# A change to a kernel

A Trainium2 kernel in Tile for eight cores. Each change is traced through the code before it is run; then its result is given, and at the end why.

## The inputs

From the reference program:

~~~python
D_MODEL = 2048
BATCH = 1
SEQ = 512
DEPTH = 1
GRID_W = 64
NA_HEADS = 16
NA_HEAD_DIM = 64
NA_WIDTH = NA_HEADS * NA_HEAD_DIM
NA_WIN_ROWS = 8
NA_WIN_COLS = 16
NA_QBLOCK_COLS = 16
NA_KBLOCK_COLS = NA_QBLOCK_COLS + NA_WIN_COLS
ML_HEADS = 4
ML_HEAD_DIM = 256
ML_WIDTH = ML_HEADS * ML_HEAD_DIM
ML_CHUNK = 128
CONV_WIDTH = 3
D_FF = 5504
LN_EPS = 1e-5
NEG_BIG = -1e30
DEEPNORM_ALPHA = (2 * DEPTH) ** 0.25
DEEPNORM_BETA = (8 * DEPTH) ** -0.25
IN_SIZES = (3 * NA_WIDTH, ML_WIDTH, ML_WIDTH, ML_WIDTH, ML_WIDTH, 4 * ML_HEADS, 2 * D_MODEL)
IN_WIDTH = sum(IN_SIZES)
IN_SPLIT_POINTS = tuple(int(v) for v in np.cumsum(IN_SIZES)[:-1])
kernel_name = "hybrid_natten_mlstm_convglu_deepnorm"
_drawn_inputs = setup_float32
def setup_float32(seed: int = 0) -> dict:
    key = jax.random.key(0)
    ks = jax.random.split(key, 20)
    f32 = jnp.float32
    nrm = lambda k, shape, sc: jax.random.normal(k, shape, f32) * sc
    L = DEPTH
    return {
        "x": nrm(ks[0], (BATCH, SEQ, D_MODEL), 1.0),
        "w_in": nrm(ks[1], (L, D_MODEL, IN_WIDTH), D_MODEL ** -0.5),
        "na_rpb": nrm(ks[2], (L, NA_HEADS, 2 * NA_WIN_ROWS - 1, 2 * NA_WIN_COLS - 1), 0.1),
        "ml_conv_w": nrm(ks[3], (L, CONV_WIDTH, 2 * ML_WIDTH), CONV_WIDTH ** -0.5),
        "ml_conv_b": nrm(ks[4], (L, 2 * ML_WIDTH), 0.02),
        "ml_igate_b": nrm(ks[5], (L, 2 * ML_HEADS), 0.1),
        "ml_fgate_b": jnp.linspace(3.0, 6.0, 2 * ML_HEADS, dtype=f32)[None, :] + nrm(ks[6], (L, 2 * ML_HEADS), 0.1),
        "ml_norm_w": 1.0 + nrm(ks[7], (L, ML_WIDTH), 0.1),
        "w_branch_na": nrm(ks[8], (L, NA_WIDTH, D_MODEL), NA_WIDTH ** -0.5),
        "w_branch_ml": nrm(ks[9], (L, ML_WIDTH, D_MODEL), ML_WIDTH ** -0.5),
        "w_out": nrm(ks[10], (L, D_MODEL, D_MODEL), D_MODEL ** -0.5 * DEEPNORM_BETA),
        "ln1_g": 1.0 + nrm(ks[11], (L, D_MODEL), 0.1),
        "ln1_b": nrm(ks[12], (L, D_MODEL), 0.02),
        "ffn_w_up": nrm(ks[13], (L, D_MODEL, 2 * D_FF), D_MODEL ** -0.5),
        "ffn_conv_w": nrm(ks[14], (L, CONV_WIDTH, D_FF), CONV_WIDTH ** -0.5),
        "ffn_conv_b": nrm(ks[15], (L, D_FF), 0.02),
        "ffn_w_down": nrm(ks[16], (L, D_FF, D_MODEL), D_FF ** -0.5 * DEEPNORM_BETA),
        "ln2_g": 1.0 + nrm(ks[17], (L, D_MODEL), 0.1),
        "ln2_b": nrm(ks[18], (L, D_MODEL), 0.02),
    }
def setup_float32(seed=0):
    import zlib
    import numpy as np
    out = dict(_drawn_inputs(seed))
    spreads = {}
    factors = {'na_rpb': 8.0,
     'ml_conv_b': 8.0,
     'ml_igate_b': 46.005,
     'ml_norm_w': 3.755,
     'ln1_b': 2.775,
     'ffn_conv_b': 8.0,
     'ln2_b': 2.856}
    for name, (base, spread) in spreads.items():
        noise = np.random.default_rng([zlib.crc32(name.encode()), seed]).standard_normal(out[name].shape)
        drawn = base * np.exp(spread * noise) if base else spread * noise
        out[name] = __import__('jax').numpy.asarray(drawn.astype(out[name].dtype))
    for name, factor in factors.items():
        out[name] = (out[name] * factor).astype(out[name].dtype)
    return out
def setup_inputs():
    return {k: jnp.asarray(v).astype(jnp.bfloat16) for k, v in setup_float32(0).items()}
~~~

## The kernel

This version passes the check below.

~~~python
import concourse.bass as bass
from concourse import mybir
from concourse.libnrt import PhysicalAddress
from concourse.kernels.custom_comms.operand import DstId, remote_transfer
from concourse.kernels.custom_comms.subchip_allgather import plan
BF = mybir.dt.bfloat16
F32 = mybir.dt.float32
A = mybir.ActivationFunctionType
OP = mybir.AluOpType
X = mybir.AxisListType.X
ds = bass.ds
GROUPS = [list(range(8))]
ALPHA = 2.0 ** 0.25
EPS = 1e-5
NEG = -1e30
def input_shard_spec():
    C = ("core_a", "core_b", "hbm")
    return {
        "na_rpb": (None, C, None, None),
        "w_branch_na": (None, None, C),
        "w_branch_ml": (None, None, C),
        "w_out": (None, C, None),
        "ffn_conv_w": (None, None, C),
        "ffn_conv_b": (None, C),
        "ffn_w_down": (None, C, None),
    }
def kernel(tc, ins, outs):
    nc = tc.nc
    V, S, G, T, SP = nc.vector, nc.scalar, nc.gpsimd, nc.tensor, nc.sync
    from contextlib import ExitStack
    ctx = ExitStack()
    with ctx:
        ET = mybir.EngineType
        ctx.enter_context(tc.manual_schedule(engines={ET.PE, ET.SP, ET.DVE, ET.Activation}))
        wp = ctx.enter_context(tc.sbuf_pool(name="wp", bufs=1))
        ps = ctx.enter_context(tc.psum_pool(name="ps", bufs=6))
        ptp = ctx.enter_context(tc.psum_pool(name="pt", bufs=2))
        dp = ctx.enter_context(tc.tile_pool(name="dr", bufs=1, space=bass.MemoryType.DRAM))
        def mm_tile(shape, dt=F32):
            return ps.tile(shape, dt, name="mm", tag="mm")
        def tp_tile(shape, dt=F32):
            return ptp.tile(shape, dt, name="tp", tag="tp")
        def after(later, earlier):
            tc.add_manual_dep(later.ins, earlier.ins.name,
                              mybir.DependencyInfo(mybir.DependencyClass.Sync, mybir.DependencyReason.DATA), reason="pace")
        sent = []
        def hold(nm):
            if sent:
                tc.hold_ready_signals(GROUPS, sent[-1], stream=nm)
        pair_plan = plan(2, 0)
        assert pair_plan == plan(2, 1)
        def pair_gather(dst, src, nm):
            with tc.collective(replica_groups=GROUPS, shared_outs=[dst[:]], sems=1, stream=nm) as cc:
                for arm in tc.SwitchCoreId([ET.Pool], n=128):
                    me = pair_plan[arm.pa.phys]
                    cc.remote_dma_fused([
                        remote_transfer(dst_ids=[DstId(rid=to.rid, pnc=to.pnc)], dma_engine_mask=w.engines,
                                        remote_sem=cc.sems[0].sem, src=src, dst=dst[:, me.rank])
                        for w in me.writes for to in [PhysicalAddress.from_phys(w.dst)]])
                cc.wait_inc(cc.sems[0], 16, acquire=[dst[:]])
        wz = wp.tile([128, 512], BF, name="wz")
        V.memset(wz[:].bitcast(F32), 0.0)
        wz2 = wp.tile([1, 2], BF, name="wz2")
        identf = wp.tile([128, 128], F32, name="identf")
        V.memset(identf[:], 0.0)
        G.affine_select(out=identf[:], in_=identf[:], pattern=[[-1, 128]], compare_op=OP.not_equal, fill=1.0, base=0, channel_multiplier=1)
        identb = wp.tile([128, 128], BF, name="identb")
        idc = V.tensor_copy(identb[:], identf[:])
        x_d = ins["x"][0]
        xr = wp.tile([128, 4, 2048], BF, name="xr", tag="bigA")
        xv = x_d.rearrange("(c p) d -> p c d", p=128)
        for a, b in ((0, 256), (256, 512), (512, 1024), (1024, 1536), (1536, 2048)):
            if a == 0:
                x_ld = []
            x_ld.append(S.dma_start(out=xr[:, :, a:b], in_=xv[:, :, a:b]))
            if a == 1024:
                after(x_ld[-1], idc)
        pid = SP.partition_id()
        win = ins["w_in"][0].rearrange("(k p) n -> p k n", p=128)
        w_qk = wp.tile([128, 16, 256], BF, name="w_qk", tag="w8")
        qkcol = 3072 + 256 * (pid // 2) + 1024 * (pid % 2)
        rows = wp.tile([34, 128], BF, name="rows")
        G.memset(rows[:], 0.0)
        chbase = 256 * (pid // 2) + 1024 * (pid % 2)
        for a, b in ((0, 4), (4, 10)):
            SP.dma_start(out=w_qk[:, a:b], in_=win[:, a:b, ds(qkcol, 256)])
        SP.dma_start(out=rows[0:6, :], in_=ins["ml_conv_w"][0].rearrange("i n -> i n")[:, ds(chbase, 256)].rearrange("i (j p) -> i j p", p=128))
        SP.dma_start(out=rows[6:8, :], in_=ins["ml_conv_b"][0:1, ds(chbase, 256)].rearrange("o (j p) -> (o j) p", p=128))
        SP.dma_start(out=w_qk[:, 10:16], in_=win[:, 10:16, ds(qkcol, 256)])
        w_vg = wp.tile([128, 16, 132], BF, name="w_vg", tag="w4")
        flying, gate = [], []
        def load(out, in_):
            ld = SP.dma_start(out=out, in_=in_)
            if gate:
                after(ld, gate.pop())
            if len(flying) >= 3:
                after(ld, flying[-3])
            flying.append(ld)
            return ld
        gate.append(x_ld[3])
        load(w_vg[:, :, 0:128], win[:, :, ds(5120 + pid * 128, 128)])
        w_g16 = wp.tile([128, 16, 16], BF, name="w_g16")
        SP.dma_start(out=w_g16[:], in_=win[:, :, 7168:7184])
        gb16 = wp.tile([1, 16], BF, name="gb16")
        SP.dma_start(out=gb16[:, 0:8], in_=ins["ml_igate_b"][0:1, :])
        SP.dma_start(out=gb16[:, 8:16], in_=ins["ml_fgate_b"][0:1, :])
        w_na = wp.tile([128, 3, 16, 128], BF, name="w_na", tag="w12")
        w_o = wp.tile([128, 16, 256], BF, name="w_o", tag="wo8")
        def load_na(n):
            for i in range(2):
                load(w_na[:, n, 8 * i:8 * i + 8], win[:, 8 * i:8 * i + 8, ds(n * 1024 + pid * 128, 128)])
        load_na(1)
        load_na(0)
        zp = wp.tile([1, 64], BF, name="zp")
        G.memset(zp[:], 0.0)
        rpd = dp.tile([1, 992], BF, name="rpd")
        G.dma_start(out=rpd[:, 0:16], in_=zp[:, 0:16])
        G.dma_start(out=rpd[:, 946:992], in_=zp[:, 0:46])
        G.dma_start(out=rpd[:, 16:946], in_=ins["na_rpb"][0].rearrange("h a b -> (h a b)").rearrange("(o n) -> o n", o=1))
        m16 = wp.tile([16, 3, 32], BF, name="m16")
        G.memset(m16[:], 0.0)
        G.affine_select(out=m16[:, 0], in_=m16[:, 0], pattern=[[1, 32]], compare_op=OP.is_ge, fill=NEG, base=-7, channel_multiplier=1)
        G.affine_select(out=m16[:, 0, 16:32], in_=m16[:, 0, 16:32], pattern=[[-1, 16]], compare_op=OP.is_gt, fill=NEG, base=15 + 8 - 16, channel_multiplier=-1)
        G.affine_select(out=m16[:, 1], in_=m16[:, 1], pattern=[[1, 32]], compare_op=OP.is_ge, fill=NEG, base=-15, channel_multiplier=1)
        G.affine_select(out=m16[:, 1], in_=m16[:, 1], pattern=[[-1, 32]], compare_op=OP.is_gt, fill=NEG, base=15 + 16, channel_multiplier=-1)
        G.affine_select(out=m16[:, 2, 0:16], in_=m16[:, 2, 0:16], pattern=[[1, 16]], compare_op=OP.is_ge, fill=NEG, base=-15 - 8, channel_multiplier=1)
        G.affine_select(out=m16[:, 2], in_=m16[:, 2], pattern=[[-1, 32]], compare_op=OP.is_gt, fill=NEG, base=15 + 24, channel_multiplier=-1)
        Tb = wp.tile([16, 3, 30, 32], BF, name="Tb", tag="t12")
        for pat in range(3):
            src = bass.AP(tensor=rpd[:].tensor, offset=rpd[:].offset + 16 - 8 * pat, ap=[[1, 16], [31, 30], [1, 32]])
            G.dma_start(out=Tb[:, pat], in_=src)
        iflip = wp.tile([128, 128], BF, name="iflip")
        G.memset(iflip[:], 0.0)
        G.affine_select(out=iflip[:], in_=iflip[:], pattern=[[1, 128]], compare_op=OP.not_equal, fill=1.0, base=-127, channel_multiplier=1)
        onesf = wp.tile([128, 128], F32, name="onesf")
        V.memset(onesf[:], 1.0)
        onesb = wp.tile([1, 128], BF, name="onesb")
        V.memset(onesb[:], 1.0)
        tri = wp.tile([128, 2, 128], F32, name="tri")
        G.affine_select(out=tri[:, 0], in_=onesf[:], pattern=[[1, 128]], compare_op=OP.is_ge, fill=0.0, base=0, channel_multiplier=-1)
        G.affine_select(out=tri[:, 1], in_=onesf[:], pattern=[[-1, 128]], compare_op=OP.is_ge, fill=0.0, base=0, channel_multiplier=1)
        bigm = wp.tile([128, 2, 4, 512], BF, name="bigm", tag="br8")
        G.memset(bigm[:].bitcast(F32), 0.0)
        G.affine_select(out=bigm[:, 0], in_=bigm[:, 0], pattern=[[-128, 4], [1, 512]], compare_op=OP.is_ge, fill=1e30, base=0, channel_multiplier=-1)
        G.affine_select(out=bigm[:, 1], in_=bigm[:, 1], pattern=[[128, 4], [-1, 512]], compare_op=OP.is_ge, fill=1e30, base=0, channel_multiplier=1)
        mhalf = wp.tile([128, 4], F32, name="mhalf")
        V.memset(mhalf[:], -0.5)
        vpid = V.partition_id()
        par = vpid % 2
        head = vpid // 2
        xT = wp.tile([128, 16, 512], BF, name="xT", tag="bigB")
        qk_ps = [mm_tile([128, 512]) for _ in range(2)]
        gbrow = wp.tile([1, 132], BF, name="gbrow")
        def gate_cols():
            V.tensor_copy(w_vg[:, :, 128:132].rearrange("p k (a o) -> p k a o", o=1),
                          w_g16[:].rearrange("p k (a h) -> p k a h", h=4)[:, :, :, ds(head, 1)])
            V.memset(gbrow[:], 0.0)
            V.tensor_copy(gbrow[:, 128:132].rearrange("p (a o) -> p a o", o=1),
                          gb16[:].rearrange("p (a h) -> p a h", h=4)[:, :, ds(head, 1)])
        def qk_mm(k):
            for j in range(2):
                T.matmul(qk_ps[j][:], w_qk[:, k, j * 128:(j + 1) * 128], xT[:, k], start=(k == 0), stop=(k == 15))
        wps = mm_tile([128, 512])
        def warm(n):
            for _ in range(n):
                T.matmul(wps[:], wz[:, 0:128], wz[:], start=True, stop=True)
        warm(6)
        ppid = T.partition_id()
        AHEAD = 6
        for k in range(16 + AHEAD):
            if k < 16:
                pt = tp_tile([128, 512], BF)
                for c in range(4):
                    T.transpose(pt[:, c * 128:(c + 1) * 128], xr[:, c, k * 128:(k + 1) * 128], identb[:])
                if k % 2 == 0 or k < 5:
                    V.tensor_copy(xT[:, k], pt[:])
                else:
                    S.copy(xT[:, k], pt[:])
            if k < 2:
                warm(1)
            if AHEAD <= k < 15 + AHEAD:
                qk_mm(k - AHEAD)
        gate_cols()
        for pat in range(3):
            V.tensor_tensor(Tb[:, pat], Tb[:, pat], m16[:, pat:pat + 1].broadcast_to([16, 30, 32]), OP.add)
        Td = dp.tile([16, 6, 480], BF, name="Td")
        SP.dma_start(out=Td[:], in_=Tb[:].rearrange("q a (h d) k -> q (a h) (d k)", h=2))
        load_na(2)
        Ball = wp.tile([128, 6, 256], BF, name="Ball")
        SP.dma_start(out=Ball[:], in_=bass.AP(tensor=Td[:].tensor, offset=Td[:].offset, ap=[[32, 8], [2880, 16], [480, 6], [1, 256]]))
        for i in range(2):
            load(w_o[:, 8 * i:8 * i + 8], win[:, 8 * i:8 * i + 8, ds(6144 + 256 * (pid // 2), 256)])
        for i in range(3):
            SP.dma_start(out=rows[8 + 6 * i:13 + 6 * i, :], in_=ins["ffn_conv_w"][0, i:i + 1, 0:640].rearrange("o (j p) -> (o j) p", p=128))
            SP.dma_start(out=rows[13 + 6 * i:14 + 6 * i, 0:48], in_=ins["ffn_conv_w"][0, i:i + 1, 640:688])
        SP.dma_start(out=rows[26:31, :], in_=ins["ffn_conv_b"][0:1, 0:640].rearrange("o (j p) -> (o j) p", p=128))
        SP.dma_start(out=rows[31:32, 0:48], in_=ins["ffn_conv_b"][0:1, 640:688])
        SP.dma_start(out=rows[32:34, :], in_=ins["ml_norm_w"][0:1, ds(256 * (pid // 2), 256)].rearrange("o (j p) -> (o j) p", p=128))
        cprm_ps = tp_tile([128, 8], BF)
        T.transpose(cprm_ps[:], rows[0:8, :], identb[0:8, 0:8])
        cprm = wp.tile([128, 8], F32, name="cprm")
        V.tensor_copy(cprm[:], cprm_ps[:])
        qk_mm(15)
        mx_ctx = ExitStack()
        mx = mx_ctx.enter_context(tc.sbuf_pool(name="mx", bufs=1))
        qk_s = mx.tile([128, 3, 512], BF, name="qk_s")
        v_s = qk_s[:, 2].rearrange("p (c d) -> p c d", d=128)
        cvs = mx.tile([128, 2, 512], F32, name="cvs", tag="c4", bufs=2)
        for j in range(2):
            S.activation(cvs[:, j], qk_ps[j][:], A.Identity, bias=cprm[:, 6 + j:7 + j], scale=cprm[:, 2 + j:3 + j])
        th_ = mx.tile([128, 2, 512], F32, name="th_", tag="c4", bufs=2)
        for j in range(2):
            V.scalar_tensor_tensor(cvs[:, j, 1:512], qk_ps[j][:, 0:511], cprm[:, 0 + j:1 + j], cvs[:, j, 1:512], OP.mult, OP.add)
            V.scalar_tensor_tensor(cvs[:, j, 0:511], qk_ps[j][:, 1:512], cprm[:, 4 + j:5 + j], cvs[:, j, 0:511], OP.mult, OP.add)
            S.activation(th_[:, j], cvs[:, j], A.Tanh, scale=0.5)
        for j in range(2):
            V.scalar_tensor_tensor(qk_s[:, j], th_[:, j], 1.0, cvs[:, j], OP.add, OP.mult)
        gt = mx.tile([128, 4, 4], F32, name="gt")
        for c in range(4):
            pv = mm_tile([128, 132])
            for k in range(16):
                T.matmul(pv[:], xT[:, k, c * 128:(c + 1) * 128], w_vg[:, k], start=(k == 0), stop=False)
            T.matmul(pv[:], onesb[:], gbrow[:], start=False, stop=True)
            S.copy(v_s[:, c], pv[:, 0:128])
            V.tensor_copy(gt[:, :, c], pv[:, 128:132])
        qkp = mx.tile([128, 2, 1536], BF, name="qkp")
        pair_gather(qkp, qk_s[:].rearrange("p j t -> p (j t)"), "qkv")
        w_mg = wp.tile([128, 2, 16, 256], BF, name="w_mg", tag="w16")
        for n in range(2):
            for i in range(2):
                load(w_mg[:, n, 8 * i:8 * i + 8], win[:, 8 * i:8 * i + 8, ds(7184 + 2048 * n + pid * 256, 256)])
        wup = ins["ffn_w_up"][0].rearrange("(k p) n -> p k n", p=128)
        w_up = wp.tile([128, 16, 2, 640], BF, name="w_up")
        def load_up(n, i):
            for h in (4 * i, 4 * i + 2):
                load(w_up[:, h:h + 2, n], wup[:, h:h + 2, ds(5504 * n + pid * 688, 640)])
        load_up(0, 0)
        load_up(0, 1)
        w_rm = wp.tile([128, 16, 128], BF, name="w_rm", tag="w4")
        V.memset(w_rm[:].bitcast(F32), 0.0)
        w_br = wp.tile([128, 2, 8, 256], BF, name="w_br", tag="br8")
        load(w_br[:, 0], ins["w_branch_na"][0].rearrange("(k p) n -> p k n", p=128))
        load(w_br[:, 1], ins["w_branch_ml"][0].rearrange("(k p) n -> p k n", p=128))
        load_up(0, 2)
        load_up(0, 3)
        xres = wp.tile([128, 4, 256], BF, name="xres")
        xq = x_d.rearrange("(q r) (c f) -> q c r f", q=4, c=8)
        for q in range(4):
            SP.dma_start(out=xres[:, q], in_=xq[q][:, ds(pid * 16, 16), :])
        for n in range(2):
            load(w_rm[:, :, 64 * n:64 * n + 48], wup[:, :, ds(5504 * n + pid * 688 + 640, 48)])
        lnv = wp.tile([128, 4, 256], BF, name="lnv")
        for i, nm in enumerate(("ln1_g", "ln1_b", "ln2_g", "ln2_b")):
            v = ins[nm][0]
            SP.dma_start(out=lnv[:, i], in_=bass.AP(tensor=v.tensor, offset=v.offset, ap=[[256, 8], [0, 16], [1, 256]]))
        w_db = wp.tile([128, 2, 2048], BF, name="w_db", tag="w8")
        wdn = ins["ffn_w_down"][0]
        az = mx.tile([128, 2, 4], F32, name="az")
        V.scalar_tensor_tensor(az[:], gt[:, 2:4], -1.0, gt[:, 2:4], OP.mult, OP.max)
        S.activation(az[:], az[:], A.Exp, scale=-1.0)
        S.activation(az[:], az[:], A.Ln, bias=1.0)
        lf = mx.tile([128, 2, 4], F32, name="lf")
        V.scalar_tensor_tensor(lf[:], gt[:, 2:4], 0.0, az[:], OP.min, OP.subtract)
        cs = mx.tile([128, 2, 4], F32, name="cs")
        V.memset(cs[:], 0.0)
        zer = mx.tile([128, 4], F32, name="zer")
        V.memset(zer[:], 0.0)
        V.tensor_tensor_scan(cs[:, 0, 1:4], lf[:, 0, 0:3], zer[:, 0:3], 0.0, OP.add, OP.add)
        V.tensor_tensor_scan(cs[:, 1, 0:3][:, ::-1], lf[:, 1, 1:4][:, ::-1], zer[:, 0:3], 0.0, OP.add, OP.add)
        kst = [0, 8, 24, 32]
        qn = mx.tile([128, 4, 8, 16], BF, name="qn")
        kn = mx.tile([128, 512], BF, name="kn")
        vn = mx.tile([128, 4, 8, 32], BF, name="vn")
        def na_mm(pn, n, ks):
            for k in ks:
                T.matmul(pn[:], w_na[:, n, k], xT[:, k], start=(k == 0), stop=(k == 15))
        pk = mm_tile([128, 512])
        na_mm(pk, 1, range(16))
        bp = tp_tile([128, 2, 4])
        for d in range(2):
            T.matmul(bp[:, d], tri[:, d], lf[:, d], start=True, stop=False)
            T.matmul(bp[:, d], onesf[:], cs[:, d], start=False, stop=True)
        bc = mx.tile([128, 2, 4], F32, name="bc")
        V.tensor_copy(bc[:], bp[:])
        av = mx.tile([128, 2, 4], F32, name="av")
        V.tensor_tensor(av[:], gt[:, 0:2], bc[:], OP.subtract)
        V.tensor_copy(kn[:], pk[:])
        mb = mx.tile([128, 2, 512], F32, name="mb", tag="c4", bufs=2)
        mbh = mx.tile([128, 2, 256], F32, name="mbh")
        dw = mx.tile([128, 2, 4, 256], F32, name="dw")
        lo = mx.tile([128, 1], F32, name="lo")
        V.memset(lo[:], -3e38)
        pq = mm_tile([128, 512])
        na_mm(pq, 0, range(5))
        for d in range(2):
            pa = mm_tile([128, 512])
            for i in range(4):
                T.matmul(pa[:, i * 128:(i + 1) * 128], av[:, d, i:i + 1].broadcast_to([128, 128]), identf[:], start=True, stop=True)
            if d == 0:
                V.tensor_tensor_scan(mb[:, d], pa[:], lo[:].broadcast_to([128, 512]), -3e38, OP.max, OP.max)
            else:
                V.tensor_tensor_scan(mb[:, d, ::-1], pa[:, ::-1], lo[:].broadcast_to([128, 512]), -3e38, OP.max, OP.max)
        V.tensor_copy(mbh[:], mb[:, :, ds(par * 256, 256)])
        v2 = mx.tile([128, 4, 257], BF, name="v2")
        V.memset(v2[:, :, 256:257], 1.0)
        for r in range(2):
            S.copy(v2[:, :, r * 128:(r + 1) * 128], qkp[:, r, 1024:1536].rearrange("p (c d) -> p c d", d=128))
        for d in range(2):
            mk = mx.tile([128, 4, 256], F32, name="mk", tag="c4", bufs=2)
            V.tensor_tensor(mk[:], mbh[:, d:d + 1].broadcast_to([128, 4, 256]), bigm[:, d, :, ds(par * 256, 256)], OP.add)
            for i in range(4):
                S.activation(dw[:, d, i], mk[:, i], A.Exp, bias=av[:, d, i:i + 1], scale=-1.0)
        na_mm(pq, 0, range(5, 16))
        S.activation(qn[:].rearrange("p j r c -> p r j c"), pq[:].rearrange("p (r j c) -> p r j c", j=4, c=16), A.Copy, scale=0.125)
        pw = mx.tile([128, 2, 4, 256], BF, name="pw", tag="c4", bufs=2)
        sp_ = [mm_tile([128, 2, 256]) for _ in range(2)]
        for i in range(4):
            for j in range(2):
                T.matmul(sp_[i // 2][:, i % 2], qkp[:, 1, j * 512 + i * 128:j * 512 + (i + 1) * 128], qkp[:, 0, ds((ppid % 2) * 256 + j * 512, 256)], start=(j == 0), stop=(j == 1))
        for d in range(2):
            for ii in range(2):
                V.scalar_tensor_tensor(pw[:, d, 2 * ii:2 * ii + 2], sp_[ii][:], 1.0 / 64.0, dw[:, d, 2 * ii:2 * ii + 2], OP.mult, OP.mult)
        mc = tp_tile([128, 2, 2])
        for d in range(2):
            for u in range(2):
                T.matmul(mc[:, d, u:u + 1], mbh[0:1, d, u * 128:(u + 1) * 128], identf[0:1, 0:1], start=True, stop=True)
        emt = mx.tile([128, 2, 2], F32, name="emt")
        V.tensor_tensor(emt[:], mc[:], bc[:, :, ds(par * 2, 2)], OP.add)
        S.activation(emt[:], emt[:], A.Exp, scale=-1.0)
        pv_ = mm_tile([128, 512])
        na_mm(pv_, 2, range(8))
        ysend = wp.tile([128, 2, 512], BF, name="ysend")
        vb = mx.tile([128, 4, 2, 128], BF, name="vb")
        kgrid = kn[:].rearrange("p (r c) -> p r c", c=64)
        sps = {}
        def na_scores(jp):
            for h in range(2):
                sps[jp, h] = mm_tile([128, 2, 256])
            for jj in range(2):
                j = jp * 2 + jj
                for h in range(2):
                    T.matmul(sps[jp, h][:, jj], qn[64 * h:64 * h + 64, j].rearrange("p r c -> p (r c)"),
                             kgrid[64 * h:64 * h + 64, :, kst[j]:kst[j] + 32], start=True, stop=False)
                pat = (0, 1, 1, 2)[j]
                for h in range(2):
                    T.matmul(sps[jp, h][:, jj], iflip[:], Ball[:, pat * 2 + h], start=False, stop=True)
        pes, sms = {}, {}
        def na_exp(jp, h):
            nm = mx.tile([128, 2], F32, name="nm", bufs=2)
            V.tensor_reduce(nm[:], sps[jp, h][:], axis=X, op=OP.max, negate=True)
            sm = sms[jp, h] = mx.tile([128, 2], F32, name="sm", bufs=4)
            pe = pes[jp, h] = mx.tile([128, 2, 256], BF, name="pe", bufs=4)
            for jj in range(2):
                S.activation(pe[:, jj], sps[jp, h][:, jj], A.Exp, bias=nm[:, jj:jj + 1], accum_out=sm[:, jj:jj + 1])
        def na_div(jp, h):
            sm, pe = sms[jp, h], pes[jp, h]
            V.reciprocal(sm[:], sm[:])
            for jj in range(2):
                if h == 0:
                    V.tensor_scalar(pe[:, jj], pe[:, jj], sm[:, jj:jj + 1], None, OP.mult)
                else:
                    S.activation(pe[:, jj], pe[:, jj], A.Copy, scale=sm[:, jj:jj + 1])
        def na_pv(jp, h):
            pt = tp_tile([128, 4, 128], BF)
            for jj in range(2):
                for hf in range(2):
                    T.transpose(pt[:, jj * 2 + hf], pes[jp, h][:, jj, hf * 128:(hf + 1) * 128], identb[:])
            pT = mx.tile([128, 4, 128], BF, name="pT", bufs=2)
            V.tensor_copy(pT[:], pt[:])
            return pT
        def na_out(jp, h, pT):
            for jj in range(2):
                j = jp * 2 + jj
                for hf in range(2):
                    T.matmul(po[64 * h:64 * h + 64, j], vb[:, j, hf, 64 * h:64 * h + 64], pT[:, jj * 2 + hf], start=(hf == 0), stop=(hf == 1))
        hns, mvs = [], []
        def ml_out(u):
            pn = [mm_tile([128, 257]) for _ in range(2)]
            for d in range(2):
                for i in range(4):
                    T.matmul(pn[d][:], pw[:, d, i, u * 128:(u + 1) * 128], v2[:, i], start=(i == 0), stop=(i == 3))
            den = mx.tile([128, 2], F32, name="den", bufs=2)
            for d in range(2):
                V.scalar_tensor_tensor(den[:, d:d + 1], pn[d][:, 256:257], -1.0, emt[:, d, u:u + 1], OP.mult, OP.max)
            for d in range(2):
                V.tensor_tensor(den[:, d:d + 1], pn[d][:, 256:257], den[:, d:d + 1], OP.max)
            V.reciprocal(den[:], den[:])
            h1 = mx.tile([128, 256], F32, name="h1", bufs=2)
            S.activation(h1[:], pn[0][:, 0:256], A.Copy, scale=den[:, 0:1])
            hh = mx.tile([128, 256], F32, name="hh", bufs=2)
            V.scalar_tensor_tensor(hh[:], pn[1][:, 0:256], den[:, 1:2], h1[:], OP.mult, OP.add)
            s6 = mx.tile([128, 6], F32, name="s6", bufs=2)
            V.bn_stats(s6[:], hh[:])
            mv = mx.tile([128, 2], F32, name="mvh", bufs=2)
            V.bn_aggr(mv[:], s6[:])
            V.tensor_scalar(mv[:, 1:2], mv[:, 1:2], EPS, None, OP.add)
            G.tensor_tensor(mv[:, 1:2], mv[:, 1:2], mhalf[:, 0:1], OP.pow)
            mvs.append((hh, mv))
        ml_out(0)
        ml_out(1)
        na_scores(0)
        hh, mv = mvs[0]
        for u in range(2):
            hns.append(mx.tile([128, 256], BF, name="hn", bufs=2))
        V.tensor_scalar(hns[0][:], hh[:], mv[:, 0:1], mv[:, 1:2], OP.subtract, OP.mult)
        na_exp(0, 0)
        hh, mv = mvs[1]
        V.tensor_scalar(hns[1][:], hh[:], mv[:, 0:1], mv[:, 1:2], OP.subtract, OP.mult)
        na_exp(0, 1)
        prm_ps = tp_tile([128, 34], BF)
        T.transpose(prm_ps[:], rows[:], identb[0:34, 0:34])
        prm = wp.tile([128, 34], F32, name="prm")
        V.tensor_copy(prm[:], prm_ps[:])
        nwh = mx.tile([128, 2], F32, name="nwh")
        V.tensor_scalar(nwh[:], prm[:, 32:34], 0.5, None, OP.mult)
        og = mx.tile([128, 2, 256], F32, name="og")
        po_ = mm_tile([128, 2, 256])
        for j in range(2):
            if j == 1:
                na_scores(1)
                na_exp(1, 0)
                na_exp(1, 1)
            for k in range(16):
                T.matmul(po_[:, j], w_o[:, k, j * 128:(j + 1) * 128], xT[:, k, ds((ppid % 2) * 256, 256)], start=(k == 0), stop=(k == 15))
        na_mm(pv_, 2, range(8, 16))
        na_div(0, 0)
        na_div(0, 1)
        pTs = {}
        pTs[0, 0] = na_pv(0, 0)
        S.activation(og[:], po_[:], A.Tanh, scale=0.5)
        for j in range(2):
            V.tensor_scalar(og[:, j], og[:, j], nwh[:, j:j + 1], nwh[:, j:j + 1], OP.mult, OP.add)
        for j in range(4):
            S.copy(vn[:, j], pv_[:].rearrange("p (r c) -> p r c", c=64)[:, :, kst[j]:kst[j] + 32])
        thg = wp.tile([128, 4, 512], F32, name="thg", tag="t12")
        pns = {}
        def merge_gate(hf, n, fs=(0, 1), ks=range(16)):
            if fs[0] == 0 and ks[0] == 0:
                pns[hf, n] = mm_tile([128, 2, 256])
            pn = pns[hf, n]
            for f in fs:
                for k in ks:
                    T.matmul(pn[:, f], w_mg[:, n, k, f * 128:(f + 1) * 128], xT[:, k, hf * 256:(hf + 1) * 256], start=(k == 0), stop=(k == 15))
            if fs[-1] == 1 and ks[-1] == 15:
                S.activation(thg[:, n * 2:n * 2 + 2, hf * 256:(hf + 1) * 256], pn[:], A.Tanh, scale=0.5)
        yall = wp.tile([128, 2, 8, 512], BF, name="yall", tag="bigA")
        def send_y(b, nm):
            hold(nm)
            with tc.collective(replica_groups=GROUPS, shared_outs=[yall[:, b]], sems=1, stream=nm) as cc:
                inc = cc.remote_dma_broadcast_einops(yall[:, b], ysend[:, b], remote_sem=cc.sems[0], repeat="R p f -> S p R f")
                cc.wait_inc(cc.sems[0], inc, acquire=[yall[:, b]])
                sent.append(cc.last_trigger.ins)
                return cc.last_trigger
        pth = tp_tile([128, 2, 256], BF)
        for u in range(2):
            for j in range(2):
                T.transpose(pth[:, j, u * 128:(u + 1) * 128], hns[u][:, j * 128:(j + 1) * 128], identb[:])
        for j in range(2):
            V.tensor_tensor(ysend[:, 1, j * 256:(j + 1) * 256], pth[:, j], og[:, j], OP.mult)
        send_y(1, "ym")
        w_ou = wp.tile([128, 2, 2048], BF, name="w_ou", tag="w12")
        for i in range(2):
            load(w_ou[:, i], ins["w_out"][0, i * 128:(i + 1) * 128, :])
        def vb_t(jp):
            pt = tp_tile([128, 4, 128], BF)
            for jj in range(2):
                for hf in range(2):
                    j = jp * 2 + jj
                    T.transpose(pt[:, jj * 2 + hf], vn[:, j, hf * 4:hf * 4 + 4].rearrange("p r c -> p (r c)"), identb[:])
            S.copy(vb[:, jp * 2:jp * 2 + 2].rearrange("p a b d -> p (a b) d"), pt[:])
        merge_gate(0, 0, (0,), range(8))
        vb_t(0)
        na_div(1, 0)
        na_div(1, 1)
        merge_gate(0, 0, (0,), range(8, 16))
        pTs[0, 1] = na_pv(0, 1)
        vb_t(1)
        merge_gate(0, 0, (1,), range(8))
        po = mm_tile([128, 4, 128])
        na_out(0, 0, pTs[0, 0])
        pTs[1, 0] = na_pv(1, 0)
        na_out(0, 1, pTs[0, 1])
        pTs[1, 1] = na_pv(1, 1)
        merge_gate(0, 0, (1,), range(8, 16))
        na_out(1, 0, pTs[1, 0])
        na_out(1, 1, pTs[1, 1])
        yn = ysend[:, 0].rearrange("p (r j q) -> p j r q", j=4, q=16)
        for j in range(4):
            E = (V.tensor_copy, S.copy)[j % 2]
            E(yn[:, j], po[:, j].rearrange("p (r q) -> p r q", q=16))
        trig = send_y(0, "yn")
        gate.append(trig)
        for i in range(4):
            load_up(1, i)
        merge_gate(0, 1)
        d16 = wp.tile([128, 16], F32, name="d16")
        V.tensor_reduce(d16[:], identf[:].rearrange("p (g t) -> p t g", t=16), axis=X, op=OP.add)
        sel = wp.tile([128, 2, 32], BF, name="sel")
        V.memset(sel[:], 0.0)
        for h in range(2):
            V.tensor_copy(sel[:, h, 16 * h:16 * h + 16], d16[:])
        e8 = wp.tile([128, 128], F32, name="e8")
        V.tensor_scalar(e8[:].rearrange("p (c t) -> p c t", t=16), d16[:].rearrange("p (o t) -> p o t", o=1).broadcast_to([128, 8, 16]), 1.0 / 2048, None, OP.mult)
        mx_ctx.close()
        px = ctx.enter_context(tc.sbuf_pool(name="px", bufs=1, reuse_waits="tile"))
        w_da = px.tile([128, 4, 2048], BF, name="w_da")
        x1 = px.tile([128, 4, 256], F32, name="x1")
        ri2 = wp.tile([128, 2, 2048], BF, name="ri2", tag="wo8")
        ro2 = wp.tile([128, 2, 2048], BF, name="ro2", tag="w16")
        x1T = wp.tile([128, 4, 8, 256], BF, name="x1T", tag="bigB")
        ros = {}
        def reduce_send(q, ri, nm, a=0, b=2048):
            if q not in ros:
                ros[q] = px.tile([128, 2048], BF, name=f"ro{q}")[:] if q < 2 else ro2[:, q - 2]
            ri, ro = ri[:, a:b], ros[q][:, a:b]
            hold(nm)
            with tc.collective(replica_groups=GROUPS, shared_outs=[ro], sems=1, stream=nm) as cc:
                inc = cc.remote_dma_broadcast_einops(ro, ri, remote_sem=cc.sems[0], rearrange="R (S a) d -> S (R a) d")
                cc.wait_inc(cc.sems[0], inc, acquire=[ro])
                rs_trig.append(cc.last_trigger)
                sent.append(cc.last_trigger.ins)
        lns = {}
        def reduce_sum(q, resid):
            ro = ros[q]
            pr = tp_tile([128, 256])
            for h in range(2):
                for i in range(4):
                    T.matmul(pr[32 * i:32 * i + 32], sel[:, h], ro[:, i * 512 + h * 256:i * 512 + h * 256 + 256], start=(h == 0), stop=(h == 1))
            xs = px.tile([128, 256], F32, name="xs", bufs=2)
            sq = px.tile([128, 256], F32, name="sq")
            mv = px.tile([128, 2], F32, name="mv", bufs=2)
            V.scalar_tensor_tensor(xs[:], resid, ALPHA, pr[:], OP.mult, OP.add, accum_out=mv[:, 0:1])
            V.tensor_tensor_reduce(sq[:], xs[:], xs[:], 1.0, 256 * EPS, OP.mult, OP.add, mv[:, 1:2])
            lns[q] = (xs, mv)
        def norm(q, gi, out, behind=None):
            xs, mv = lns[q]
            m2 = tp_tile([128, 2])
            T.matmul(m2[:], e8[:], mv[:], start=True, stop=True)
            nv = px.tile([128, 1], F32, name="nv", bufs=2)
            V.tensor_scalar(nv[:], m2[:, 0:1], m2[:, 0:1], m2[:, 1:2], OP.mult, OP.subtract)
            V.tensor_scalar(nv[:], nv[:], -1.0, EPS, OP.mult, OP.max)
            pw2 = G.tensor_tensor(nv[:], nv[:], mhalf[:, 0:1], OP.pow)
            if behind:
                tc.add_manual_dep(pw2.ins, behind.name, mybir.DependencyInfo(mybir.DependencyClass.NoSync, mybir.DependencyReason.DATA), reason="order on Pool")
            V.scalar_tensor_tensor(xs[:], xs[:], m2[:, 0:1], lnv[:, gi], OP.subtract, OP.mult)
            V.scalar_tensor_tensor(out, xs[:], nv[:], lnv[:, gi + 1], OP.mult, OP.add)
        mixT = px.tile([128, 2, 512], BF, name="mixT")
        pbs = {}
        def ml_branch(q):
            pb = pbs[q] = mm_tile([128, 4, 128])
            for f in range(2):
                for r in range(8):
                    o = (r % 2) * 256 + (q % 2) * 128
                    T.matmul(pb[:, 2 + f], w_br[:, 1, r, f * 128:(f + 1) * 128], yall[:, 1, 2 * (r // 2) + q // 2, o:o + 128], start=(r == 0), stop=(r == 7))
        def na_branch(q):
            tq = slice(q * 128, (q + 1) * 128)
            pb = pbs[q]
            for f in range(2):
                for r in range(8):
                    T.matmul(pb[:, f], w_br[:, 0, r, f * 128:(f + 1) * 128], yall[:, 0, r, q * 128:(q + 1) * 128], start=(r == 0), stop=(r == 7))
            mt = px.tile([128, 4, 128], F32, name="mt", bufs=2)
            V.scalar_tensor_tensor(mt[:], thg[:, :, tq], 1.0, pb[:], OP.add, OP.mult)
            V.tensor_tensor(mixT[:, :, tq], mt[:, 0:2], mt[:, 2:4], OP.add)
        def out_proj(q):
            tq = slice(q * 128, (q + 1) * 128)
            ri = ri2[:, q % 2]
            for d in range(4):
                pw_ = mm_tile([128, 512])
                for f in range(2):
                    T.matmul(pw_[:], mixT[:, f, tq], w_ou[:, f, d * 512:(d + 1) * 512], start=(f == 0), stop=(f == 1))
                if d % 2 == 0:
                    S.mul(ri[:, d * 512:(d + 1) * 512], pw_[:], 0.5)
                else:
                    V.tensor_scalar(ri[:, d * 512:(d + 1) * 512], pw_[:], 0.5, None, OP.mult)
            reduce_send(q, ri, f"rs{q}")
        x1bs = {}
        rs_trig = []
        def ln1(q):
            norm(q, 0, x1[:, q])
            x1b = x1bs[q] = px.tile([128, 256], BF, name="x1b", bufs=2)
            V.tensor_copy(x1b[:], x1[:, q])
        def ln1_send(q):
            x1b = x1bs[q]
            pt = tp_tile([128, 2, 128], BF)
            for u in range(2):
                T.transpose(pt[:, u], x1b[:, u * 128:(u + 1) * 128], identb[:])
            xsd = px.tile([128, 8, 2, 16], BF, name="xsd", bufs=2)
            V.tensor_copy(xsd[:].rearrange("p c u t -> p u c t"), pt[:].rearrange("p u (c t) -> p u c t", t=16))
            hold(f"ag{q}")
            with tc.collective(replica_groups=GROUPS, shared_outs=[x1T[:, q]], sems=1, stream=f"ag{q}") as cc:
                inc = cc.remote_dma_broadcast_einops(x1T[:, q], xsd[:].rearrange("p c u t -> p (c u t)"), remote_sem=cc.sems[0], repeat="R p f -> S p R f")
                cc.wait_inc(cc.sems[0], inc, acquire=[x1T[:, q]])
                sent.append(cc.last_trigger.ins)
        ml_branch(0)
        ml_branch(1)
        na_branch(0)
        na_branch(1)
        merge_gate(1, 0, (0,), range(8))
        out_proj(0)
        out_proj(1)
        merge_gate(1, 0, (0,), range(8, 16))
        merge_gate(1, 0, (1,))
        reduce_sum(0, xres[:, 0])
        merge_gate(1, 1, (0,))
        ln1(0)
        reduce_sum(1, xres[:, 1])
        merge_gate(1, 1, (1,))
        ln1_send(0)
        ml_branch(2)
        ln1(1)
        na_branch(2)
        ml_branch(3)
        ln1_send(1)
        na_branch(3)
        out_proj(2)
        out_proj(3)
        gate.append(rs_trig[-1])
        load(w_db[:, 0], wdn[512:640, :])
        load(w_db[0:48, 1], wdn[640:688, :])
        load(w_db[64:112, 1], wdn[640:688, :])
        for j in range(4):
            load(w_da[:, j], wdn[j * 128:(j + 1) * 128, :])
        gx = wp.tile([128, 6, 514], F32, name="gx", tag="t12")
        V.memset(gx[:, :, 0:1], 0.0)
        V.memset(gx[:, :, 513:514], 0.0)
        hv = wp.tile([128, 2, 6, 512], BF, name="hv", tag="bigA")
        vx, hid = hv[:, 0], hv[:, 1]
        xk = x1T[:].rearrange("p q r (k t) -> p q r k t", t=16)
        def conv(j, w0, w1):
            P = 128 if j < 5 else 48
            n = w1 - w0
            cw = lambda i: prm[0:P, 8 + 6 * i + j:9 + 6 * i + j]
            cv = px.tile([128, 129], F32, name="cvx", bufs=2)
            V.tensor_scalar(cv[0:P, 0:n], gx[0:P, j, w0 + 1:w1 + 1], cw(1), prm[0:P, 26 + j:27 + j], OP.mult, OP.add)
            V.scalar_tensor_tensor(cv[0:P, 0:n], gx[0:P, j, w0:w1], cw(0), cv[0:P, 0:n], OP.mult, OP.add)
            V.scalar_tensor_tensor(cv[0:P, 0:n], gx[0:P, j, w0 + 2:w1 + 2], cw(2), cv[0:P, 0:n], OP.mult, OP.add)
            return cv
        def gelu(j, w0, w1, cv):
            P = 128 if j < 5 else 48
            n = w1 - w0
            ga = px.tile([128, 129], BF, name="ga", bufs=2)
            S.activation(ga[0:P, 0:n], cv[0:P, 0:n], A.Gelu)
            return ga
        def glu(j, w0, w1, ga):
            n = w1 - w0
            if j < 5:
                V.tensor_tensor(hid[:, j, w0:w1], ga[:, 0:n], vx[:, j, w0:w1], OP.mult)
            else:
                for b in (0, 64):
                    V.tensor_tensor(hid[b:b + 48, j, w0:w1], ga[0:48, 0:n], vx[64:112, j, w0:w1], OP.mult)
        def up(q, mid=None):
            t0 = q * 128
            w0, w1 = (0 if q == 0 else t0 - 1), (512 if q == 3 else t0 + 127)
            last = None
            for n, j in enumerate((5, 0, 1, 2, 3, 4)):
                pg = mm_tile([128, 2, 128])
                if j < 5:
                    for g in range(2):
                        for k in range(16):
                            T.matmul(pg[:, g], w_up[:, k, g, j * 128:(j + 1) * 128], xk[:, q, :, k, :], start=(k == 0), stop=(k == 15))
                    S.copy(gx[:, j, 1 + t0:129 + t0], pg[:, 0])
                    S.copy(vx[:, j, t0:128 + t0], pg[:, 1])
                else:
                    for k in range(16):
                        T.matmul(pg[:, 0], w_rm[:, k], xk[:, q, :, k, :], start=(k == 0), stop=(k == 15))
                    S.copy(gx[0:48, j, 1 + t0:129 + t0], pg[0:48, 0])
                    V.tensor_copy(vx[64:112, j, t0:128 + t0], pg[64:112, 0])
                if last:
                    ga = gelu(last[0], w0, w1, last[1])
                cv = conv(j, w0, w1)
                if last:
                    glu(last[0], w0, w1, ga)
                last = (j, cv)
                if mid and n in mid:
                    mid[n]()
            glu(j, w0, w1, gelu(j, w0, w1, cv))
            if mid and 6 in mid:
                mid[6]()
        def down(q, mid=None):
            tq = slice(q * 128, (q + 1) * 128)
            ri = ri2[:, q % 2]
            for dd in range(2):
                pds = [mm_tile([128, 512]) for _ in range(2)]
                for d in range(2):
                    b = 64 * d
                    if q == 3 and dd == 1 and d == 1:
                        T.matmul(pds[d][:, 0:256], hid[b:b + 48, 5, tq], w_db[b:b + 48, 1, 1536:1792], start=True, stop=False)
                        continue
                    T.matmul(pds[d][:], hid[b:b + 48, 5, tq], w_db[b:b + 48, 1, (dd * 2 + d) * 512:(dd * 2 + d + 1) * 512], start=True, stop=False)
                o = dd * 1024
                if q == 3 and dd == 1:
                    ph = mm_tile([128, 256])
                    b = 64
                    T.matmul(ph[:], hid[b:b + 48, 5, tq], w_db[b:b + 48, 1, 1792:2048], start=True, stop=False)
                    n = 0
                    for p, lo_, hi_, E in ((pds[0][:], 1024, 1536, S.copy), (pds[1][:, 0:256], 1536, 1792, S.copy), (ph[:], 1792, 2048, S.copy)):
                        for j in range(5):
                            if mid and (dd, n) in mid:
                                mid[dd, n]()
                            n += 1
                            wj = w_da[:, j] if j < 4 else w_db[:, 0]
                            T.matmul(p, hid[:, j, tq], wj[:, lo_:hi_], start=False, stop=(j == 4))
                        E(ri[:, lo_:hi_], p)
                else:
                    for n, (j, d) in enumerate([(j, d) for j in range(5) for d in range(2)]):
                        if mid and (dd, n) in mid:
                            mid[dd, n]()
                        wj = w_da[:, j] if j < 4 else w_db[:, 0]
                        T.matmul(pds[d][:], hid[:, j, tq], wj[:, (dd * 2 + d) * 512:(dd * 2 + d + 1) * 512], start=False, stop=(j == 4))
                    S.copy(ri[:, o:o + 512], pds[0][:])
                    V.tensor_copy(ri[:, o + 512:o + 1024], pds[1][:])
                if q == 3 and dd == 0:
                    reduce_send(q, ri, f"rs{q}{dd}", o, o + 1024)
            if q < 3:
                reduce_send(q, ri, f"rd{q}")
        oq = outs[0][0].rearrange("(q n) d -> q n d", q=4)
        fins, falls = {}, {}
        def norm2(q):
            fins[q] = px.tile([128, 256], BF, name="fin", bufs=2)
            norm(q, 2, fins[q][:], sent[-1] if q == 3 else None)
        def gather_send(cc, q, a, b, sem):
            f8 = falls[q][:].rearrange("p (c f) -> p c f", c=8)
            return cc.remote_dma_broadcast_einops(f8[:, a:b], fins[q][16 * a:16 * b], remote_sem=sem, repeat="R (c t) f -> S (R t) c f", sizes={"c": b - a})
        def new_fall(q):
            falls[q] = px.tile([128, 2048], BF, name="fall", bufs=2)
        def gather(q, parts=((0, 8),)):
            new_fall(q)
            fall = falls[q]
            f8 = fall[:].rearrange("p (c f) -> p c f", c=8)
            hold(f"fi{q}")
            with tc.collective(replica_groups=GROUPS, shared_outs=[fall[:]], sems=len(parts), stream=f"fi{q}") as cc:
                incs = [gather_send(cc, q, a, b, sem) for (a, b), sem in zip(parts, cc.sems)]
                for (a, b), sem, inc in zip(parts, cc.sems, incs):
                    cc.wait_inc(sem, inc, acquire=[f8[:, a:b]])
                sent.append(cc.last_trigger.ins)
        def store(q):
            fall = falls[q]
            for h in range(2):
                if q == 3:
                    (SP, S)[h].dma_start(out=oq[q][:, 1024 * h:1024 * h + 1024], in_=fall[:, 1024 * h:1024 * h + 1024])
                else:
                    SP.dma_start(out=oq[q, 64 * h:64 * h + 64], in_=fall[64 * h:64 * h + 64])
        def finish_q(q):
            norm2(q)
            gather(q)
            store(q)
        up(0, {1: lambda: reduce_sum(2, xres[:, 2]), 2: lambda: reduce_sum(3, xres[:, 3]), 3: lambda: ln1(2), 4: lambda: ln1(3)})
        up(1, {0: lambda: ln1_send(2), 2: lambda: ln1_send(3)})
        down(0)
        up(2, {2: lambda: reduce_sum(0, x1[:, 0]), 6: lambda: finish_q(0)})
        down(1)
        up(3, {2: lambda: reduce_sum(1, x1[:, 1]), 6: lambda: finish_q(1)})
        down(2)
        down(3, {(1, 2): lambda: reduce_sum(2, x1[:, 2]), (1, 8): lambda: norm2(2)})
        new_fall(2)
        ri, ro, fall = ri2[:, 1, 1024:2048], ros[3][:, 1024:2048], falls[2]
        hold("rs31")
        with tc.collective(replica_groups=GROUPS, shared_outs=[ro, fall[:]], sems=2, stream="rs31") as cc:
            i0 = cc.remote_dma_broadcast_einops(ro, ri, remote_sem=cc.sems[0], rearrange="R (S a) d -> S (R a) d")
            i1 = gather_send(cc, 2, 0, 8, cc.sems[1])
            cc.wait_inc(cc.sems[0], i0, acquire=[ro])
            cc.wait_inc(cc.sems[1], i1, acquire=[fall[:]])
            sent.append(cc.last_trigger.ins)
        store(2)
        reduce_sum(3, x1[:, 3])
        norm2(3)
        gather(3, ((0, 4), (4, 8)))
        store(3)
~~~

## The check

Each version is built for the chip and then run in the instruction-level simulator with its race detector on. The run must end, and the outputs must be finite and agree with the reference within bounds. A version can fail by a data race, a semaphore race, a deadlock, NaN or inf, wrong values, a read of memory that it has not written, or a refusal by the build. The simulator fills memory that was never written with NaN and refuses most reads of bytes that still belong to an earlier tile. Tile gives a tile its slot at its first write; tiles of one tag take their slots in the order in which the code first writes them, while other ready work may be reordered; a deadlock over slots is found when the kernel is built.

## Change 1, to the kernel above

~~~diff
--- before.py
+++ after.py
@@ -509,23 +509,34 @@
         ro2 = wp.tile([128, 2, 2048], BF, name="ro2", tag="w16")
         x1T = wp.tile([128, 4, 8, 256], BF, name="x1T", tag="bigB")
         ros = {}
+        def reduce_add(q, ri, nm):
+            ros[q] = px.tile([128, 256], BF, name="rc", bufs=2)[:]
+            hold(nm)
+            with tc.collective(replica_groups=GROUPS, shared_outs=[ros[q]], shared_ins=[ri], sems=1, stream=nm) as cc:
+                inc = cc.remote_dma_broadcast_einops(ros[q], ri.rearrange("p (c f) -> p c f", c=8), remote_sem=cc.sems[0], reduce="R (S t) c f -> S (c t) f", op=OP.add)
+                cc.wait_inc(cc.sems[0], inc, acquire=[ros[q]])
+                sent.append(cc.last_trigger.ins)
+                rs_trig.append(cc.last_trigger)
         def reduce_send(q, ri, nm, a=0, b=2048):
-            if q not in ros:
-                ros[q] = px.tile([128, 2048], BF, name=f"ro{q}")[:] if q < 2 else ro2[:, q - 2]
+            if a == 0:
+                ros[q] = ro2[:, q % 2]
             ri, ro = ri[:, a:b], ros[q][:, a:b]
             hold(nm)
             with tc.collective(replica_groups=GROUPS, shared_outs=[ro], sems=1, stream=nm) as cc:
                 inc = cc.remote_dma_broadcast_einops(ro, ri, remote_sem=cc.sems[0], rearrange="R (S a) d -> S (R a) d")
                 cc.wait_inc(cc.sems[0], inc, acquire=[ro])
+                sent.append(cc.last_trigger.ins)
                 rs_trig.append(cc.last_trigger)
-                sent.append(cc.last_trigger.ins)
         lns = {}
         def reduce_sum(q, resid):
             ro = ros[q]
-            pr = tp_tile([128, 256])
-            for h in range(2):
-                for i in range(4):
-                    T.matmul(pr[32 * i:32 * i + 32], sel[:, h], ro[:, i * 512 + h * 256:i * 512 + h * 256 + 256], start=(h == 0), stop=(h == 1))
+            if ro.shape[1] == 256:
+                pr = ro
+            else:
+                pr = tp_tile([128, 256])
+                for h in range(2):
+                    for i in range(4):
+                        T.matmul(pr[32 * i:32 * i + 32], sel[:, h], ro[:, i * 512 + h * 256:i * 512 + h * 256 + 256], start=(h == 0), stop=(h == 1))
             xs = px.tile([128, 256], F32, name="xs", bufs=2)
             sq = px.tile([128, 256], F32, name="sq")
             mv = px.tile([128, 2], F32, name="mv", bufs=2)
@@ -572,7 +583,7 @@
                     S.mul(ri[:, d * 512:(d + 1) * 512], pw_[:], 0.5)
                 else:
                     V.tensor_scalar(ri[:, d * 512:(d + 1) * 512], pw_[:], 0.5, None, OP.mult)
-            reduce_send(q, ri, f"rs{q}")
+            reduce_add(q, ri, f"rs{q}")
         x1bs = {}
         rs_trig = []
         def ln1(q):
@@ -712,7 +723,7 @@
                 if q == 3 and dd == 0:
                     reduce_send(q, ri, f"rs{q}{dd}", o, o + 1024)
             if q < 3:
-                reduce_send(q, ri, f"rd{q}")
+                (reduce_add if q in (0, 1) else reduce_send)(q, ri, f"rd{q}")
         oq = outs[0][0].rearrange("(q n) d -> q n d", q=4)
         fins, falls = {}, {}
         def norm2(q):
~~~

### Trace

1. The diff, hunk by hunk.
 - New `reduce_add`: tile `rc` [128,256] BF in `px`, two slots; collective with `shared_outs=[ros[q]]`, `shared_ins=[ri]`, one semaphore, and an einops `reduce=` with `op=OP.add`. It appends to `sent` and `rs_trig`.
 - `reduce_send`: the `ro0`/`ro1` tiles go, `ros[q] = ro2[:, q % 2]` when `a == 0`, and two list appends swap.
 - `reduce_sum`: for width 256, `pr = ro`; otherwise a `tp` PSUM tile and eight matmuls as before.
 - `out_proj`: all four quarters now call `reduce_add`.
 - `down`: q=0 and q=1 call `reduce_add`, q=2 calls `reduce_send`. Quarter 3 keeps `rs30` and `rs31`.

2. Index map. The old path sent "R (S a) d -> S (R a) d", and `sel` summed over R, so row a with columns `i*512 + h*256 ..` landed in partition 32i+16h+a. With c=2i+h that is 16c+a. The new string is "R (S t) c f -> S (c t) f" on `ri.rearrange("p (c f) -> p c f", c=8)`: c has size 8, f 256, S 8 and t 16. Column block c, row t goes to partition 16c+t, with R absent on the right and therefore summed. First trip c=0,t=0: partition 0. Middle c=3,t=5: 53, and the old form gives i=1,h=1, 32+16+5=53. Last c=7,t=15: 127. `xres`, loaded as `q c r f` with rows `pid*16`, has the same layout. The maps agree.

3. Is each `ros[q]` the right object at each read?
 - rs0..rs3 set `ros[0..3]` to `rc` slices, read by `reduce_sum(q, xres[:, q])` for 0..3. The last two run inside `up(0)`, before any `down`.
 - `down(0)` and `down(1)` rebind `ros[0]` and `ros[1]` to new `rc` tiles, read in `up(2)` and `up(3)`.
 - `down(2)` binds `ros[2]=ro2[:,0]`, width 2048, read at `(1, 2)` in `down(3)` through the matmul branch.
 - `down(3)` calls `reduce_send(..., 0, 1024)` with a=0, so `ros[3]=ro2[:,1]`, and the tail takes `ros[3][:,1024:2048]`. If the old `if q not in ros` had stayed, `ros[3]` would still be a 256-wide `rc`; the new `if a == 0` prevents that.
 `rs_trig` is defined after the function but before the first call.

4. Slots of `rc`: rs0→slot 0, rs1→1, rs2→0, rs3→1, rd0→0, rd1→1. Could the third tile wait on a reader that comes later? `reduce_sum(0)` and `reduce_sum(1)` stand before `out_proj(2)`; `reduce_sum(2)` and `reduce_sum(3)` stand in `up(0)`, before `down(0)`. Each earlier tile's only reader, the `scalar_tensor_tensor`, precedes its successor's writer. No slot cycle. A peer's write into a slot is announced through `shared_outs`, as for the earlier receive buffers.

5. Space. Removed: two tiles of 4096 B per partition. Added: 2×512 B. `px` shrinks. `ro2` keeps tag "w16", and `w_mg`'s last reads are in `merge_gate(1, 1, (1,))`. Its first write moves from rs2 to rd2, later still.

6. Operand legality of `pr`. `V.scalar_tensor_tensor(xs[:], resid, ALPHA, pr[:], ...)` now reads two SBUF tensors. The Trainium skill's hang rule concerns inputs that start in different quadrants; `rc`, `xres` and `x1` all start at partition 0. A BF second input beside an F32 one needs no cast, since VectorE computes in FP32. The `wait_inc` with `acquire=[ros[q]]` stands before the read in each case.

7. Precision. Eight BF partials were previously summed in fp32 PSUM; now the result is stored once in BF. The skill lists an elementwise add inside the DMA engines (CCE ADD). Even if each of seven adds rounded to bf16, the relative error would be roughly a percent of the branch term, which is then added to `ALPHA*resid` and normalised into a BF output. Rounding to bf16 is already present in `ri`, `mixT` and `hid`. Whether the builder objects to a BF sum is not visible in the printed lines.

8. Is `ri` safe as a source? A reduction across R must read the `ri` of eight cores, so a peer's DMA may read this core's bytes. Before: each peer must not read until `ri` is written. `shared_ins=[ri]` declares the buffer to the collective, so the ready signal covers the `S.mul` and `V.tensor_scalar` writers. After: `ri2[:,0]` is rewritten by `out_proj(2)`, then by `down(0)`, then `down(2)`. The own `wait_inc` names only `ros[q]`.

9. Does the program order alone close that? `out_proj(2)` follows the transposes of `ln1_send(1)` on TensorE, which wait on `ln1(1)` and hence on this core's rs1. By `hold`, every peer's rs1 ready signal follows its rs0 trigger. A trigger is issue, not completion, and the skill warns that DMAs are not ordered by queue position. So data flow alone proves peers issued rs0, not that their reads ended. The protection must come from the `shared_ins` declaration, which marks the region as accessed by the whole group; its implementation is left out. The same holds for rs1→rs3, rs2→rd0, rs3→rd1, rd0→rd2 and rd1→rs30.

10. Semaphores and deadlock. Each call has its own `sems=1` and its own stream name (rs0..3, rd0, rd1), and waits for exactly the returned `inc`. The ready of rs1 is held behind the rs0 trigger, which needs the peers' rs0 ready, held behind "yn". The chain runs one way, identically on all cores. `gate.append(rs_trig[-1])` takes the rs3 trigger, already issued in program order. The swap of the two appends changes neither list's contents.

11. Removed work. In the narrow branch the eight matmuls and one `tp` tile vanish, with their wait on `ro`; the VectorE read of `rc` now carries that wait itself. `sel` is still used for q=2 and q=3 of the second reduction.

12. Weighing. Layout, bindings, slots, space, operands and semaphores all close. The riskiest access is a peer's read of `ri2` against its next rewrite, covered by `shared_ins=[ri]`; that declaration rather than the data flow carries the order. Nothing printed shows it failing, so the forecast is a pass, with a data race on `ri2` as the main residual risk and a builder refusal of the BF sum second.

Verdict before the run: it passes the check (chance of passing: 68 in 100).

### Result

The version passed the check.

## Why change 1 passed

A near version deadlocked:

~~~text
concourse.bass_interp.DeadlockException: Deadlock detected!
Tile ro2_1103 (needed by I-1205, InstRemoteDMABroadcastHostgenTriggerAnt from kernel.py::525) is waiting for a slot of tag 'w16' of pool 'wp' (bufs=1); all of that tag's slots are held by w_mg_601.
If the tiles on a line above must be live at the same time, raise bufs= for their tag or give some of them another tag.
Core 0, ins I-1207, InstRemoteDMABroadcastHostgenTriggerAnt from kernel.py::526 deadlocked waiting for instruction I-1205, InstRemoteDMABroadcastHostgenTriggerAnt from kernel.py::525 to complete in instruction I-1207
[cut]
~~~

From that version to this one:

~~~diff
--- before.py
+++ after.py
@@ -584,5 +584,5 @@
                 else:
                     V.tensor_scalar(ri[:, d * 512:(d + 1) * 512], pw_[:], 0.5, None, OP.mult)
-            (reduce_add if q in (2, 3) else reduce_send)(q, ri, f"rs{q}")
+            reduce_add(q, ri, f"rs{q}")
         x1bs = {}
         rs_trig = []
~~~

The change could most easily have broken at tag `w16` (`bufs=1`), which `ro2` shares with `w_mg`. What keeps it right is `reduce_add(q, ri, f"rs{q}")` in `out_proj` for all four quarters: rs0 to rs3 land in `rc`, in `px`, so `ro2` is first written by rd2, long after `merge_gate(1, 1, (1,))`, the last read of `w_mg`.

The near version used `(reduce_add if q in (2, 3) else reduce_send)`. There `ros[0] = ro2[:, q % 2]`, so the collective that `out_proj(0)` opens needs the slot `w_mg_601` still holds; the message says so for `ro2_1103` and I-1205, from the line before that of I-1207, which waits for it. The return edge is read from the code, so likely: `w_mg` is freed only by `merge_gate(1, 1, ...)`, and its matmuls stand on TensorE behind the matmuls of `reduce_sum(0, xres[:, 0])`, which read that `ro2`. In the kernel before the change `ro0` and `ro1` lived in `px`, and `ro2` began at rs2, also after the last gate.

The deciding rule comes from the message: a tile cannot be written while an earlier tile of its tag holds the only slot.

Rewriting `ri2` is closed by data flow: with `reduce=` the count of 64 is the peers' reads of this core's source, and `reduce_sum` waits for it through `acquire=[ros[q]]`. The `m2` matmul then precedes the next rewrite's matmuls on TensorE.

On a chip. No chip run of this version is shown, and a pass in the simulator leaves that open.

The trace in hindsight. The forecast was right. Step 5 decided it: last reads of `w_mg` in `merge_gate(1, 1, (1,))`, first write of `ro2` at rd2.

Step 4, "A peer's write into a slot", is false: with `reduce=` each receiver pulls, and no peer writes `rc`. Step 9, "data flow alone proves peers issued rs0, not that their reads ended", is false: the awaited count is 64 reads of this core's source, so a finished `reduce_sum(0)` proves them ended. Step 9's next claim, "The protection must come from the `shared_ins` declaration", and step 12's "that declaration rather than the data flow carries the order" fail with it.

Step 9 also rested on left-out lines for `shared_ins`. The pass settles, for the simulator, the BF-sum refusal and the `ri2` race that step 12 left open.

To carry over. When a receive buffer is rebound to a tile sharing a one-slot tag, find that tile's new first write and check that the old holder's last reader does not stand, on an in-order engine, behind a consumer of that write. For a collective with `reduce=`, check what the awaited count counts before judging when the source may be rewritten.
